# A change to a kernel

A Trainium2 kernel in raw Bass. Each change is traced through the code before it is run; then its result is given, and at the end why.

## The inputs

From the reference program:

~~~python
D_MODEL = 1024
BATCH = 1
SEQ = 256
DEPTH = 1
A_HEADS = 8
A_HEAD_DIM = 64
A_WIDTH = A_HEADS * A_HEAD_DIM
MOBA_BLOCK = 256
MOBA_TOPK = 3
MOBA_Q_CHUNK = 32
REL_BUCKETS = 32
REL_MAX_DIST = 128
B_HEADS = 8
B_HEAD_DIM = 64
B_WIDTH = B_HEADS * B_HEAD_DIM
DECAY_LORA = 64
AAA_LORA = 64
GATE_LORA = 160
GN_EPS = 64e-5
COL_A = 3 * A_WIDTH
COL_B = 3 * B_WIDTH + DECAY_LORA + AAA_LORA + GATE_LORA
COL_G = 2 * D_MODEL
TOTAL_IN = COL_A + COL_B + COL_G
PEER_HEADS = 8
PEER_NKEYS = 128
PEER_EXPERTS = PEER_NKEYS * PEER_NKEYS
PEER_TOPK = 16
PEER_QDIM = 256
PEER_HALF = PEER_QDIM // 2
PEER_CHUNK = 128
RMS_EPS = 1e-6
NEG = -1e30
kernel_name = 'moba_rwkv7_peer_hybrid'
_drawn_inputs = setup_inputs
def setup_inputs(seed: int = 0) -> dict:
    key = jax.random.key(seed)
    ks = jax.random.split(key, 26)
    f32 = jnp.float32
    L = DEPTH
    def nrm(k, shape, scale):
        return jax.random.normal(k, shape, f32) * scale
    ratio = jnp.arange(B_WIDTH, dtype=f32) / (B_WIDTH - 1)
    return {
        'x': nrm(ks[0], (BATCH, SEQ, D_MODEL), 1.0),
        'norm1_g': 1.0 + nrm(ks[1], (L, D_MODEL), 0.02),
        'w_in': nrm(ks[2], (L, D_MODEL, TOTAL_IN), D_MODEL ** -0.5),
        'rwkv_mu': jax.random.uniform(ks[3], (L, COL_B), f32),
        'w0': (-6.5 + 5.0 * ratio ** 0.85)[None, :] + nrm(ks[4], (L, B_WIDTH), 0.1),
        'w_lora_up': nrm(ks[5], (L, DECAY_LORA, B_WIDTH), 0.1),
        'a0': nrm(ks[6], (L, B_WIDTH), 0.1),
        'a_lora_up': nrm(ks[7], (L, AAA_LORA, B_WIDTH), AAA_LORA ** -0.5),
        'g_lora_up': nrm(ks[8], (L, GATE_LORA, B_WIDTH), GATE_LORA ** -0.5),
        'k_k': 0.85 + nrm(ks[9], (L, B_WIDTH), 0.05),
        'k_a': 1.0 + nrm(ks[10], (L, B_WIDTH), 0.05),
        'r_k': nrm(ks[11], (L, B_HEADS, B_HEAD_DIM), 0.1),
        'lnx_g': 1.0 + nrm(ks[12], (L, B_WIDTH), 0.02),
        'lnx_b': nrm(ks[13], (L, B_WIDTH), 0.02),
        'w_proj_a': nrm(ks[14], (L, A_WIDTH, D_MODEL), A_WIDTH ** -0.5),
        'w_proj_b': nrm(ks[15], (L, B_WIDTH, D_MODEL), B_WIDTH ** -0.5),
        'w_out': nrm(ks[16], (L, D_MODEL, D_MODEL), D_MODEL ** -0.5),
        'norm2_g': 1.0 + nrm(ks[17], (L, D_MODEL), 0.02),
        'peer_wq': nrm(ks[18], (L, D_MODEL, PEER_HEADS * PEER_QDIM), D_MODEL ** -0.5),
        'peer_subkeys': nrm(ks[19], (L, PEER_HEADS, 2, PEER_NKEYS, PEER_HALF), PEER_HALF ** -0.5),
        'peer_u': nrm(ks[20], (L, PEER_EXPERTS, D_MODEL), D_MODEL ** -0.5),
        'peer_v': nrm(ks[21], (L, PEER_EXPERTS, D_MODEL), 0.5),
        'rel_bias': nrm(ks[22], (A_HEADS, REL_BUCKETS), 0.5),
        'normf_g': 1.0 + nrm(ks[23], (D_MODEL,), 0.02),
    }
def setup_inputs(seed=0):
    import zlib
    import numpy as np
    out = dict(_drawn_inputs(seed))
    spreads = {}
    factors = {'lnx_g': 2.976, 'lnx_b': 2.873, 'normf_g': 2.902}
    for name, (base, spread) in spreads.items():
        noise = np.random.default_rng([zlib.crc32(name.encode()), seed]).standard_normal(out[name].shape)
        drawn = base * np.exp(spread * noise) if base else spread * noise
        out[name] = jnp.asarray(drawn.astype(out[name].dtype))
    for name, factor in factors.items():
        out[name] = (out[name] * factor).astype(out[name].dtype)
    return out
~~~

## The kernel

This version passes the check below. Parts that the changes do not touch are left out, as marked.

~~~python
import math
from contextlib import ExitStack
import concourse.bass as bass
from concourse import mybir
F32 = mybir.dt.float32
F32R = mybir.dt.float32r
BF16 = mybir.dt.bfloat16
U32 = mybir.dt.uint32
ALU = mybir.AluOpType
ACT = mybir.ActivationFunctionType
AX_X = mybir.AxisListType.X
P = 128
T = 256
NT = T // P
D = 1024
KT = D // P
HEADS = 8
HD = 64
W = HEADS * HD
CT = W // P
LORA = 64
GLORA = 160
NB_IN = 28
NB_GATE = 16
NKEYS = 128
TOPK = 16
RMS_EPS = 1e-6
GN_EPS = 64e-5
NEG = -1e30
LOWEST = -3.0e38
RAW = 4
HALF = NKEYS // 2
V_N1, V_N2, V_NF = 0, 8, 16
V_W0, V_A0, V_KK, V_KA, V_RK, V_LG, V_LB = 24, 28, 32, 36, 40, 44, 48
V_MU = 52
NMIX = 15
NVEC = V_MU + NMIX
C_ID, C_ONE, C_BLK, C_IOTA, C_M4, C_NM1, C_NM1T, C_LV = 0, 128, 256, 384, 512, 1024, 1152, 1280
LEVELS = [2, 4, 8, 16, 32, 64]
NCONST = C_LV + 128 * len(LEVELS)
def block_program(nc, x, w_in, w_proj, w_out, w_q, u_t, v_t, vecs, lora_wa, lora_g, rel_bias_t, bucket_onehot,
                  consts, subkeys_t, out):
    with ExitStack() as ctx:
        def sb(name, shape, dt=F32):
            return ctx.enter_context(nc.sbuf_tensor(name, shape, dt))
        def sem(name):
            return ctx.enter_context(nc.semaphore(name))
        arena_at = -(-nc.sbuf_base // 32) * 32
        arena = sb("arena", [P, P * T])
        xT = sb("xT", [P, KT, T])
        xh = sb("xh", [P, KT, T], F32R)
        xl = sb("xl", [P, KT, T], F32R)
        raw_at = -(-nc.sbuf_base // 32) * 32
        raw = sb("raw", [P, RAW, D])
        lo = nc.alloc_sbuf_tensor_at("lo", [P, RAW, D], F32R, offset=raw_at)
        hi = sb("hi", [P, RAW, D], F32R)
        con = sb("con", [P, NCONST])
        vec = sb("vec", [P, NVEC])
        i1T = sb("i1T", [P, T])
        i2T = sb("i2T", [P, T])
        gT = sb("gT", [P, T])
        oh1 = sb("oh1", [P, 2, 4, P])
        oh2 = sb("oh2", [P, 2, 4, P])
        small = sb("small", [P, 64])
        PS = ctx.enter_context(nc.psum_tensor("PS", [P, 8, 512], F32))
        bias_dram = nc.dram_tensor("bias_rows", [HEADS, P, 512], F32, kind="Internal").ap()
        ident = con[:, C_ID:C_ID + P]
        ones = con[:, C_ONE:C_ONE + P]
        blk = con[:, C_BLK:C_BLK + P]
        iota = con[:, C_IOTA:C_IOTA + P]
        mask4 = con[:, C_M4:C_M4 + 512]
        zeros = con[:, C_LV:C_LV + 256].bitcast(BF16)
        gh, gl = xh[:, 0:4, :], xl[:, 0:4, :]
        def area(a, n, *shape):
            v = arena[:, a:a + n]
            if len(shape) == 2:
                return v.rearrange("p (a b) -> p a b", b=shape[1])
            if len(shape) == 3:
                return v.rearrange("p (a b c) -> p a b c", b=shape[1], c=shape[2])
            return v
# ... lines 81 to 100 left out
        def slot(n):
            return area(R0 + 1024 * n, 1024, CT, T)
        gB, bonus, bh, kh, vtok = slot(0), slot(1), slot(4), slot(5), area(R0 + 6144, 1024, NT, W)
        KR = area(R0 + 2048, 2048, CT, 2, T)
# ... lines 105 to 108 left out
        E = area(R0 + 12288, CT * 2 * 129, CT, 2, 129)
# ... lines 110 to 113 left out
        X = area(R0 + 16384, 2048, 16, P)
        XT = area(R0 + 18432, 2048, 16, P)
# ... lines 116 to 118 left out
        ST = area(R0 + 24064, 256, CT, HD)
        osb, ocen, osq = area(R0 + 16384, 1024, CT, T), area(R0 + 17408, 1024, CT, T), area(R0 + 18432, 1024, CT, T)
        coef = area(0, P * T, P, T)
        qT = area(16384, 4096, 16, T)
        subk = area(20480, 2048, 16, P)
        S = area(22528, 4096, 2, 16, P)
        tv = area(26624, 512, 2, 256)
        ti = area(27136, 512, 2, 256).bitcast(U32)
        tif = area(27648, 512, 2, 256)
        cand = area(28160, 2048, HEADS, 256)
        eqt = area(30208, 2048, P, TOPK)
        bp = area(32256, 128).bitcast(U32)
        bpa = area(32384, 128).bitcast(U32)
        bpf = area(32512, 128)
        bvs = area(16384, 256, 2, P)
        i1s = area(16640, 256, 2, P)
        i2s = area(16896, 256, 2, P)
        landed = [sem(f"unit_landed{j}") for j in range(RAW)]
        hi_made = sem("hi_made")
        lo_dve = sem("lo_made_by_vector")
        lo_pool = sem("lo_made_by_gpsimd")
        unit_done = sem("unit_multiplied")
        act_evac = sem("act_evacuated")
        dve_evac = sem("dve_evacuated")
        dve_step = sem("dve_step")
        pe_step = sem("pe_step")
# ... lines 145 to 162 left out
        p1_ps, p1_sb, x_ps, x_sb = sem("p1_ps"), sem("p1_sb"), sem("x_ps"), sem("x_sb")
        g_ps, g_sb, sk_ps, sk_sb, st_ps, st_sb = (sem("g_ps"), sem("g_sb"), sem("sk_ps"), sem("sk_sb"), sem("st_ps"),
                                                  sem("st_sb"))
        o_ps, o_sb, mu_ps, cen_sb, var_ps, ob_made = (sem("o_ps"), sem("o_sb"), sem("mu_ps"), sem("cen_sb"),
                                                      sem("var_ps"), sem("ob_made"))
        y_made, h_made = sem("y_made"), sem("h_made")
        subk_in, score_ps, score_sb = sem("subk_in"), sem("score_ps"), sem("score_sb")
        shift_made, exp_made, picks_made, picks_ps, picks_sb = (sem("shift_made"), sem("exp_made"), sem("picks_made"),
                                                                sem("picks_ps"), sem("picks_sb"))
        hot_made, hot_ps, hot_dve, hot_act = sem("hot_made"), sem("hot_ps"), sem("hot_dve"), sem("hot_act")
        ge_made, coef_made, acc_open = sem("gelu_made"), sem("coef_made"), sem("acc_open")
        gh_made, gl_made, acc_done = sem("gh_made"), sem("gl_made"), sem("acc_done")
        zero_made = sem("zero_made")
        fin_ps, fin_sb, stored = sem("fin_ps"), sem("fin_sb"), sem("stored")
        U_IN, U_PROJ, U_OUT, U_Q, U_U, U_V = 0, 44, 52, 60, 76, 204
        U_END = 332
        block = ctx.enter_context(nc.Block())
        @block.sync
        def _(sp):
            def load(src, j):
                sp.dma_start(raw[:, j, :], src).then_inc(landed[j], 16)
            sp.dma_start(xin, x.rearrange("(n p) d -> p n d", p=P)).then_inc(x_in, 16)
            sp.dma_start(con[:], consts).then_inc(const_in, 16)
            sp.dma_start(vec[:], vecs).then_inc(const_in, 16)
            for j in range(RAW):
                load(w_in[j], j)
            with sp.Fori(1, U_PROJ // 4) as i:
                for j in range(RAW):
                    sp.wait_ge(unit_done, 4 * i + (j - 3))
                    load(w_in[4 * i + j], j)
            for dst, src in ((lwa, lora_wa), (lg0, lora_g[0:P]), (lg1[0:GLORA - P], lora_g[P:GLORA]),
                             (bonehot[0:33], bucket_onehot), (relb[0:32, 0:8], rel_bias_t)):
                sp.dma_start(dst, src).then_inc(lora_in, 16)
            for g in range(U_PROJ, U_OUT):
                sp.wait_ge(unit_done, g - 3)
                load(w_proj[g - U_PROJ], g % 4)
                if g == U_PROJ + 1:
                    sp.wait_ge(rows_sb, 1)
                    sp.dma_start(bias_dram, rowsb[0:HEADS, :].unsqueeze(1).to_broadcast([HEADS, P, 512])
                                 ).then_inc(rows_out, 16)
                    sp.wait_ge(rows_out, 16)
                    for qt, k0, nk in ((0, 0, P), (1, P, T)):
                        src = bass.AP(bias_dram.tensor, T - 1 - qt * P, [[511, P], [512 * P, HEADS], [1, nk]])
                        sp.dma_start(biasT[:, :, k0:k0 + nk], src).then_inc(bias_in, 16)
            for g in range(U_OUT, U_Q):
                sp.wait_ge(unit_done, g - 3)
                load(w_out[g - U_OUT], g % 4)
            with sp.Fori(0, 4) as i:
                for j in range(RAW):
                    sp.wait_ge(unit_done, 4 * i + (U_Q + j - 3))
                    load(w_q[4 * i + j], j)
            for j in range(RAW):
                sp.wait_ge(unit_done, U_U + j - 3)
                load(u_t[j], j)
            sp.wait_ge(h_made, 8)
            sp.dma_start(subk, subkeys_t).then_inc(subk_in, 16)
            with sp.Fori(1, 32) as i:
                for j in range(RAW):
                    sp.wait_ge(unit_done, 4 * i + (U_U + j - 3))
                    load(u_t[4 * i + j], j)
            for j in range(RAW):
                sp.wait_ge(unit_done, U_V + j - 3)
                load(v_t[j], j)
            with sp.Fori(1, 32) as i:
                for j in range(RAW):
                    sp.wait_ge(unit_done, 4 * i + (U_V + j - 3))
                    load(v_t[4 * i + j], j)
            for n in range(4):
                sp.wait_ge(fin_sb, n + 1)
                sp.dma_start(out.rearrange("(n p) d -> n p d", p=P)[n // 2, :, 512 * (n % 2):512 * (n % 2) + 512],
                             xin[:, n // 2, 512 * (n % 2):512 * (n % 2) + 512]).then_inc(stored, 16)
            sp.wait_ge(stored, 64)
        @block.tensor
        def _(pe):
            mm = nc.tensor.matmul
            def splits_ready(g, lo_sem, lo_count):
                pe.wait_ge(hi_made, g + 1)
                pe.wait_ge(lo_sem, lo_count)
            def product(ps, s, mh, ml, k0=0, k1=KT):
                for k in range(k0, k1):
                    c = slice(P * k, P * k + P)
                    mm(ps, hi[:, s, c], mh[:, k, :], start=(k == k0), stop=False)
                    mm(ps, hi[:, s, c], ml[:, k, :], start=False, stop=False)
                    last = mm(ps, lo[:, s, c], mh[:, k, :], start=False, stop=(k == k1 - 1))
                return last
            def sum_of_squares(n):
                pe.wait_ge(sq_made, n + 1)
                for k in range(KT):
                    last = mm(PS[:, 2, 0:T], ones, sq[:, k, :], start=(k == 0), stop=(k == KT - 1))
                last.then_inc(ss_made, 1)
# ... lines 253 to 263 left out
            with pe.Fori(0, U_PROJ // 4) as i:
                for j in range(4):
                    splits_ready(4 * i + j, lo_dve, 4 * i + (j + 1))
                    pe.wait_ge(act_evac, 4 * i + (j + 1))
                    product(PS[:, j % 2, 0:T], j, xh, xl).then_inc(unit_done, 1)
            evacs = U_PROJ
            pe.wait_ge(lora_in, 80)
            pe.wait_ge(dve_step, REL_ROW)
            mm(PS[0:8, 2, :], relb[0:33, 0:8], bonehot[0:33, :], start=True, stop=True).then_inc(rows_ps, 1)
            pe.wait_ge(act_evac, 2 + evacs)
            for n in range(NT):
                for c in range(CT):
# ... lines 276 to 305 left out
            for c in range(CT):
# ... lines 307 to 314 left out
                mm(PS[:, 5, 0:T], lg0[:, col], mix[:, 13, :], start=True, stop=False)
                mm(PS[:, 5, 0:T], lg1[0:32, col], mix[0:32, 14, :], start=False, stop=True).then_inc(lor_ps, 1)
            pe.wait_ge(kk_sq, 1)
            pe.wait_ge(oa_made, 2)
# ... lines 319 to 418 left out
            for g in range(U_PROJ, U_OUT):
                splits_ready(g, lo_pool, g - U_PROJ + 1)
                if g >= U_PROJ + 2:
                    pe.wait_ge(dve_evac, g - U_PROJ - 1)
                product(PS[:, g % 2, 0:T], g % 4, oh, ol, 0, 4)
                product(PS[:, g % 2, T:2 * T], g % 4, oh, ol, 4, 8).then_inc(unit_done, 1)
            pe.wait_ge(y_made, 8)
            for g in range(U_OUT, U_Q):
                splits_ready(g, lo_dve, g - 7)
                if g >= U_OUT + 2:
                    pe.wait_ge(h_made, g - U_OUT - 1)
                product(PS[:, g % 2, 0:T], g % 4, xh, xl).then_inc(unit_done, 1)
            sum_of_squares(1)
            pe.wait_ge(xn_made, 2)
            with pe.Fori(0, 4) as i:
                for j in range(4):
                    splits_ready(4 * i + (U_Q + j), lo_dve, 4 * i + (U_Q + j - 7))
                    pe.wait_ge(act_evac, 4 * i + (evacs + j + 1))
                    product(PS[:, j % 2, 0:T], j, xh, xl).then_inc(unit_done, 1)
            evacs += 16
            pe.wait_ge(act_evac, evacs + 2)
            pe.wait_ge(subk_in, 16)
            for m in range(8):
                n, q = m // 4, m % 4
                if m >= 4:
                    pe.wait_ge(score_sb, m - 3)
                for u in range(4 * q, 4 * q + 4):
                    last = mm(PS[:, 4 + m % 4, P * (u % 4):P * (u % 4) + P], qT[:, u, P * n:P * n + P], subk[:, u, :],
                              start=True, stop=True)
                last.then_inc(score_ps, 1)
            with pe.Fori(0, HALF // 4) as i:
                for j in range(4):
                    splits_ready(4 * i + (U_U + j), lo_pool, 4 * i + (8 + j + 1))
                    pe.wait_ge(act_evac, 4 * i + (evacs + j + 1))
                    product(PS[:, j % 2, 0:T], j, xh, xl).then_inc(unit_done, 1)
            evacs += HALF
            pe.wait_ge(picks_made, 1)
            pe.wait_ge(score_sb, 8)
            for b, src in ((2, i1s), (3, i2s), (4, bvs)):
                for n in range(NT):
                    last = nc.tensor.transpose(PS[:, b, P * n:P * n + P], src[:, n, :], ident)
                last.then_inc(picks_ps, 1)
            pe.wait_ge(picks_sb, 3)
            with pe.Fori(0, T // 8) as i:
                for f in range(2):
                    pe.wait_ge(hot_made, 2 * i + (f + 1))
                    pe.wait_ge(hot_dve, 2 * i + (f + 1))
                    pe.wait_ge(hot_act, 2 * i + (f + 1))
                    for k in range(4):
                        mm(PS[:, 5 + f, HALF * k:HALF * k + HALF], oh1[:, f, k, :], oh2[:, f, k, 0:HALF], start=True,
                           stop=True)
                        last = mm(PS[:, 2 + f, HALF * k:HALF * k + HALF], oh1[:, f, k, :], oh2[:, f, k, HALF:],
                                  start=True, stop=True)
                    last.then_inc(hot_ps, 1)
            with pe.Fori(0, HALF // 4) as i:
                for j in range(4):
                    splits_ready(4 * i + (U_U + HALF + j), lo_pool, 4 * i + (8 + HALF + j + 1))
                    pe.wait_ge(act_evac, 4 * i + (evacs + j + 1))
                    product(PS[:, j % 2, 0:T], j, xh, xl).then_inc(unit_done, 1)
            evacs += HALF
            pe.wait_ge(act_evac, evacs + 2)
            pe.wait_ge(zero_made, 1)
            for b in range(4):
                mm(PS[:, b, :], zeros[:, 0:P], zeros, start=True, stop=False, skip_group_check=True)
            with pe.Fori(0, NKEYS // 4) as i:
                for j in range(4):
                    splits_ready(4 * i + (U_V + j), lo_dve, 4 * i + (U_U + j - 7))
                    pe.wait_ge(gh_made, 4 * i + (j + 1))
                    pe.wait_ge(gl_made, 4 * i + (j + 1))
                    s = j
                    for k in range(KT):
                        o = PS[:, k // 2, T * (k % 2):T * (k % 2) + T]
                        c = slice(P * k, P * k + P)
                        mm(o, hi[:, s, c], gh[:, s, :], start=False, stop=False, skip_group_check=True)
                        mm(o, hi[:, s, c], gl[:, s, :], start=False, stop=False, skip_group_check=True)
                        last = mm(o, lo[:, s, c], gh[:, s, :], start=False, stop=False, skip_group_check=True)
                    last.then_inc(unit_done, 1)
            for b in range(4):
                mm(PS[:, b, :], zeros[:, 0:P], zeros, start=False, stop=True,
                   skip_group_check=True).then_inc(acc_done, 1)
            pe.wait_ge(h_made, 12)
            sum_of_squares(2)
            pe.wait_ge(xn_made, 3)
            for m in range(4):
                for k in range(4):
# ... lines 504 to 507 left out
        def _(act):
            def make_hi(G, j):
                act.wait_ge(landed[j], 16 * G + 16)
                nc.scalar.copy(hi[:, j, :], raw[:, j, :]).then_inc(hi_made, 1)
            def next_hi(G, j):
                make_hi(G if j < 2 else G + 1, (j + 2) % 4)
            def squares(n):
                act.wait_ge([xt_sb, h_made, h_made][n], [4, 8, 12][n])
                nc.scalar.activation(sq, xT[:], ACT.Square).then_inc(sq_made, 1)
                act.wait_ge(inv_made, n + 1)
                nc.scalar.activation(rstd, rstd, ACT.Sqrt).then_inc(root_made, 1)
# ... lines 519 to 521 left out
            with act.Fori(0, NB_IN // 4) as i:
                for j in range(4):
                    next_hi(i, j)
                    act.wait_ge(unit_done, 4 * i + (j + 1))
                    nc.scalar.copy(pT[:, 4 * i + j, :], PS[:, j % 2, 0:T]).then_inc(act_evac, 1)
            nc.scalar.preload_act_table(ACT.Sigmoid)
            with act.Fori(0, NB_GATE // 4) as i:
                for j in range(4):
                    next_hi(i + NB_IN // 4, j)
                    act.wait_ge(unit_done, 4 * i + (NB_IN + j + 1))
                    nc.scalar.activation(gates[:, 4 * i + j, :], PS[:, j % 2, 0:T], ACT.Sigmoid).then_inc(act_evac, 1)
            act.wait_ge(rows_ps, 1)
            nc.scalar.copy(rowsb[0:HEADS, :], PS[0:HEADS, 2, :]).then_inc(rows_sb, 1)
            for n in range(NT):
                act.wait_ge(vA_ps, n + 1)
                nc.scalar.copy(vtokA[:, n, :], PS[:, 3 + n, :]).then_inc(vA_sb, 1)
            act.wait_ge(mix_made, 1)
            nc.scalar.activation(mix[0:LORA, 12, :], mix[0:LORA, 12, :], ACT.Tanh).then_inc(lor_act, 1)
# ... lines 540 to 546 left out
            for h in range(HEADS):
                act.wait_ge(pt_ps, h + 1)
                nc.scalar.copy(PTs[:, h, :], PS[:, [0, 1, 5, 6][h % 4], 0:384]).then_inc(pt_sb, 1)
            act.wait_ge(oa_made, 2)
            for c in range(CT):
# ... lines 552 to 554 left out
                nc.scalar.activation(aB[:, c, :], PS[:, 1, 0:T], ACT.Sigmoid,
                                     bias=vec[:, V_A0 + c:V_A0 + c + 1]).then_inc(lor_sb, 1)
                nc.scalar.copy(gB[:, c, :], PS[:, 5, 0:T]).then_inc(lor_g, 1)
            act.wait_ge(kk_ss, 1)
            nc.scalar.activation(tmp.rearrange("p a b -> p (a b)"), PS[:, 3:5, :].rearrange("p a b -> p (a b)"),
# ... lines 560 to 569 left out
            for n, dst in enumerate((vtok[:, 0, :], vtok[:, 1, :], tokk, tokb)):
                act.wait_ge(tok_ps, n + 1)
                nc.scalar.copy(dst, PS[:, (0, 1, 3, 4)[n], :]).then_inc(tok_sb, 1)
            act.wait_ge(gn_inv, 1)
            nc.scalar.activation(osb, osb, ACT.Sqrt).then_inc(gn_root, 1)
            for g in range(U_PROJ, U_Q):
                next_hi(g // 4, g % 4)
            squares(1)
            with act.Fori(0, 4) as i:
                for j in range(4):
                    next_hi(i + U_Q // 4, j)
                    act.wait_ge(unit_done, 4 * i + (U_Q + j + 1))
                    nc.scalar.copy(qT[:, 4 * i + j, :], PS[:, j % 2, 0:T]).then_inc(act_evac, 1)
            for m in range(8):
                act.wait_ge(score_ps, m + 1)
                nc.scalar.copy(S[:, m // 4, 4 * (m % 4):4 * (m % 4) + 4, :].rearrange("p a b -> p (a b)"),
                               PS[:, 4 + m % 4, :]).then_inc(score_sb, 1)
            nc.scalar.preload_act_table(ACT.Gelu)
            with act.Fori(0, HALF // 4) as i:
                for j in range(4):
                    next_hi(i + U_U // 4, j)
                    act.wait_ge(unit_done, 4 * i + (U_U + j + 1))
                    nc.scalar.activation(coef[:, 4 * i + j, :], PS[:, j % 2, 0:T], ACT.Gelu).then_inc(act_evac, 1)
            act.wait_ge(shift_made, 2)
            nc.scalar.activation(bvs, bvs, ACT.Exp).then_inc(exp_made, 1)
            act.wait_ge(picks_ps, 3)
            act.sem_inc(hot_act, 2)
            with act.Fori(0, T // 8) as i:
                for f in range(2):
                    act.wait_ge(hot_ps, 2 * i + (f + 3))
                    nc.scalar.copy(coef[:, HALF:, bass.ds(8 * i + 4 * f, 4)],
                                   PS[:, 2 + f, 0:4 * HALF].rearrange("p (t k) -> p k t", t=4)).then_inc(hot_act, 1)
            nc.scalar.preload_act_table(ACT.Gelu)
            with act.Fori(0, HALF // 4) as i:
                for j in range(4):
                    next_hi(i + (U_U + HALF) // 4, j)
                    act.wait_ge(unit_done, 4 * i + (U_U + HALF + j + 1))
                    act.wait_ge(coef_made, 4 * i + (j + 1))
                    nc.scalar.activation(oh1[:, j % 2, 0:2, :].rearrange("p a b -> p (a b)"), PS[:, j % 2, 0:T],
                                         ACT.Gelu).then_inc(act_evac, 1)
            def v_unit(i, j, last=False):
                act.wait_ge(unit_done, 4 * i + (U_V + j - 3))
                nc.scalar.copy(gh[:, j, :], coef[:, 4 * i + j, :]).then_inc(gh_made, 1)
                if not last:
                    next_hi(i + U_V // 4, j)
            act.wait_ge(coef_made, HALF + 2)
            with act.Fori(0, NKEYS // 4 - 1) as i:
                for j in range(4):
                    v_unit(i, j)
            for j in range(4):
                v_unit(NKEYS // 4 - 1, j, j >= 2)
            squares(2)
        @block.gpsimd
        def _(pool):
            for g in range(U_PROJ, U_OUT):
                pool.wait_ge(hi_made, g + 1)
                nc.gpsimd.tensor_tensor(lo[:, g % 4, :], raw[:, g % 4, :], hi[:, g % 4, :].bitcast(F32),
                                        ALU.subtract).then_inc(lo_pool, 1)
            with pool.Fori(0, NKEYS // 4) as i:
                for j in range(4):
                    pool.wait_ge(hi_made, 4 * i + (U_U + j + 1))
                    nc.gpsimd.tensor_tensor(lo[:, j, :], raw[:, j, :], hi[:, j, :].bitcast(F32),
                                            ALU.subtract).then_inc(lo_pool, 1)
        @block.vector
        def _(dve):
            steps = [0]
            def link(ins):
                steps[0] += 1
                ins.then_inc(dve_step, 1)
                dve.wait_ge(dve_step, steps[0])
            V = nc.vector
            def make_lo(g, j):
                dve.wait_ge(hi_made, g)
                V.tensor_tensor(lo[:, j, :], raw[:, j, :], hi[:, j, :].bitcast(F32),
                                ALU.subtract).then_inc(lo_dve, 1)
            def per_channel(a):
                return vec[:, a:a + 1]
            def rms_scale(n, gain):
# ... lines 648 to 658 left out
                link(V.tensor_copy(xh[:], xn))
                V.tensor_tensor(xl[:], xn, xh[:].bitcast(F32), ALU.subtract).then_inc(xn_made, 1)
            V.memset(relb[0:64, :], NEG).then_inc(dve_step, 1)
            steps[0] += 1
# ... lines 663 to 668 left out
            with dve.Fori(0, U_PROJ // 4) as i:
                for j in range(4):
                    make_lo(4 * i + (j + 1), j)
            dve.wait_ge(act_evac, 2 + U_PROJ)
            dve.wait_ge(bias_in, 32)
            for h in range(HEADS):
# ... lines 675 to 693 left out
            def split_out(dst0, src):
                link(V.tensor_copy(oh[:, dst0[0]:dst0[1], :], src))
                return V.tensor_tensor(ol[:, dst0[0]:dst0[1], :], src, oh[:, dst0[0]:dst0[1], :].bitcast(F32),
                                       ALU.subtract)
# ... lines 698 to 752 left out
            def bcast4(a):
                return con[:, a:a + P].unsqueeze(1).to_broadcast([P, 4, P])
            def bank4(b):
                return PS[:, b, :].rearrange("p (a b) -> p a b", a=4)
# ... lines 757 to 774 left out
            for n in range(NT):
                dve.wait_ge(g_ps, n + 1)
                V.tensor_copy(Gs.rearrange("p (a b) -> p a b", a=2), PS[:, 0:3:2, 0:T]).then_inc(g_sb, 1)
                dve.wait_ge(sk_ps, n + 1)
                V.tensor_scalar(nSK[:, n, :], PS[:, 1, :], -1.0, None, ALU.mult).then_inc(sk_sb, 1)
                if n == 0:
                    dve.wait_ge(st_ps, 1)
# ... lines 782 to 813 left out
            for g in range(U_PROJ, U_OUT):
                k = g - U_PROJ
                dve.wait_ge(unit_done, g + 1)
                V.tensor_tensor(ya, PS[:, g % 2, 0:T], gates[:, k, :], ALU.mult)
                last = V.tensor_tensor(yb, PS[:, g % 2, T:2 * T], gates[:, KT + k, :], ALU.mult)
# ... lines 819 to 821 left out
                link(V.tensor_copy(xh[:, k, :], ya))
                V.tensor_tensor(xl[:, k, :], ya, xh[:, k, :].bitcast(F32), ALU.subtract).then_inc(y_made, 1)
                dve.wait_ge(y_made, k + 1)
            make_lo(U_OUT + 1, 0)
            make_lo(U_OUT + 2, 1)
            for g in range(U_OUT, U_Q):
                if g < U_Q - 2:
                    make_lo(g + 3, (g + 2) % 4)
                k = g - U_OUT
                dve.wait_ge(unit_done, g + 1)
                V.tensor_tensor(xT[:, k, :], xT[:, k, :], PS[:, g % 2, 0:T], ALU.add).then_inc(h_made, 1)
            dve.wait_ge(h_made, 8)
# ... lines 834 to 837 left out
            for n in range(NT):
                dve.wait_ge(score_sb, 8)
                def top16(values, vals, idx):
                    N = len(values)
# ... lines 842 to 866 left out
                for side, dst in ((0, i1s), (1, i2s)):
# ... lines 868 to 872 left out
                    link(V.tensor_tensor(eqt, bpf.unsqueeze(2).to_broadcast([P, P, TOPK]),
                                         iota[:, 0:TOPK].unsqueeze(1).to_broadcast([P, P, TOPK]), ALU.is_equal))
                    e4 = eqt.rearrange("p (h k) j -> p h k j", h=HEADS)
                    link(V.tensor_tensor(e4, e4, ti4[:, :, side, :].unsqueeze(2).to_broadcast([P, HEADS, TOPK, TOPK]),
                                         ALU.mult))
                    link(V.tensor_reduce(dst[:, n, :], eqt, AX_X, ALU.add))
                b3 = bvs[:, n, :].rearrange("p (h k) -> p h k", k=TOPK)
                V.tensor_copy(small[:, 0:8].unsqueeze(2), b3[:, :, 0:1]).then_inc(dve_step, 1)
                steps[0] += 1
# ... lines 882 to 884 left out
            dve.wait_ge(exp_made, 1)
            b4 = bvs.rearrange("p n (h k) -> p (n h) k", k=TOPK)
            link(V.tensor_reduce(small[:, 0:16], b4, AX_X, ALU.add))
            link(V.reciprocal(small[:, 16:32], small[:, 0:16]))
            V.tensor_tensor(b4, b4, small[:, 16:32].unsqueeze(2).to_broadcast([P, 16, TOPK]),
                            ALU.mult).then_inc(picks_made, 1)
            for b, dst in ((2, i1T), (3, i2T), (4, gT)):
                dve.wait_ge(picks_ps, b - 1)
                V.tensor_copy(dst[:], PS[:, b, 0:T]).then_inc(picks_sb, 1)
            dve.wait_ge(picks_sb, 3)
            def one_hots(i, f):
                dve.wait_ge(hot_ps, 2 * i + (f + 1))
                for k in range(4):
                    t = 8 * i + (4 * f + k)
                    V.tensor_scalar(oh1[:, f, k, :], iota, i1T[:, bass.ds(t, 1)], gT[:, bass.ds(t, 1)], ALU.is_equal,
                                    ALU.mult)
                    last = V.tensor_scalar(oh2[:, f, k, :], iota, i2T[:, bass.ds(t, 1)], None, ALU.is_equal)
                last.then_inc(hot_made, 1)
            def apply_gates(i, f):
                dve.wait_ge(hot_ps, 2 * i + (f + 3))
                c = coef[:, 0:HALF, bass.ds(8 * i + 4 * f, 4)]
                V.tensor_tensor(c, PS[:, 5 + f, 0:4 * HALF].rearrange("p (t k) -> p k t", t=4), c,
                                ALU.mult).then_inc(hot_dve, 1)
            dve.sem_inc(hot_dve, 2)
            dve.wait_ge(act_evac, 2 + U_PROJ + 16 + HALF)
            one_hots(0, 0)
            one_hots(0, 1)
            with dve.Fori(0, T // 8 - 1) as i:
                for f in range(2):
                    apply_gates(i, f)
                    one_hots(i + 1, f)
            for f in range(2):
                apply_gates(T // 8 - 1, f)
            dve.wait_ge(hot_act, 2 + T // 4)
            dve.sem_inc(coef_made, 2)
            with dve.Fori(0, HALF // 4) as i:
                for j in range(4):
                    dve.wait_ge(act_evac, 4 * i + (U_PROJ + 16 + HALF + j + 3))
                    c = coef[:, 4 * i + (HALF + j), :]
                    V.tensor_tensor(c, c, oh1[:, j % 2, 0:2, :].rearrange("p a b -> p (a b)"), ALU.mult).then_inc(coef_made, 1)
            with dve.Fori(0, NKEYS // 4) as i:
                for j in range(4):
                    make_lo(4 * i + (U_V + j + 1), j)
                    dve.wait_ge(gh_made, 4 * i + (j + 1))
                    V.tensor_tensor(gl[:, j, :], coef[:, 4 * i + j, :], gh[:, j, :].bitcast(F32),
                                    ALU.subtract).then_inc(gl_made, 1)
            for b in range(4):
                dve.wait_ge(acc_done, b + 1)
                V.tensor_tensor(xT[:, 2 * b:2 * b + 2, :], xT[:, 2 * b:2 * b + 2, :],
                                PS[:, b, :].rearrange("p (a b) -> p a b", a=2), ALU.add).then_inc(h_made, 1)
            dve.wait_ge(h_made, 12)
            rms_scale(2, V_NF)
            for m in range(4):
                dve.wait_ge(fin_ps, m + 1)
                V.tensor_copy(xin[:, m // 2, 512 * (m % 2):512 * (m % 2) + 512], PS[:, 4 + m, :]).then_inc(fin_sb, 1)
REL_ROW = 1
def chunk_head(m):
    return m // 8, HD * (m % 8 // 4), m % 4
def shape_constants(np):
# ... lines 944 to 946 left out
    c[:, C_ONE:C_ONE + P] = 1
    c[:, C_BLK:C_BLK + P] = r[:, None] // HD == r[None, :] // HD
    c[:, C_IOTA:C_IOTA + P] = r[None, :]
    strict, incl = r[None, :] > r[:, None], r[None, :] >= r[:, None]
    for n, m in enumerate((strict, incl, strict, incl)):
        c[:, C_M4 + P * n:C_M4 + P * n + P] = m
    def lower_left(n):
        t, s = r[:, None], r[None, :]
        return (t // (2 * n) == s // (2 * n)) & (t // n % 2 == 1) & (s // n % 2 == 0)
# ... lines 956 to 971 left out
def kernel(**inputs):
# ... lines 973 to 977 left out
    def units(w):
        n = w.shape[1] // P
        return _np.ascontiguousarray(w.reshape(KT, P, n, P).transpose(2, 1, 0, 3)).reshape(n, P, D)
    def cols(a):
        return a.reshape(-1, P).T
# ... lines 983 to 1011 left out
    for name, a in arrays.items():
        a = _np.ascontiguousarray(a)
        sent[f"in_{name}"] = a
        args.append(nc.dram_tensor(f"in_{name}", a.shape, _mybir.dt.from_np(a.dtype), kind="ExternalInput").ap())
    args.append(nc.dram_tensor("out_0", (T, D), F32, kind="ExternalOutput").ap())
# ... lines 1017 to 1020 left out
~~~

## The check

Each version is built for the chip and then run in the instruction-level simulator with its race detector on. The run must end, and the outputs must be finite and agree with the reference within bounds. A version can fail by a data race, a semaphore race, a deadlock, NaN or inf, wrong values, a read of memory that it has not written, or a refusal by the build. The simulator fills memory that was never written with NaN and refuses most reads of bytes that still belong to an earlier tile.

## Change 1, to the kernel above

~~~diff
--- before.py
+++ after.py
@@ -30,6 +30,7 @@
 LOWEST = -3.0e38
 RAW = 4
 HALF = NKEYS // 2
+PICKS_AT = 12
 V_N1, V_N2, V_NF = 0, 8, 16
 V_W0, V_A0, V_KK, V_KA, V_RK, V_LG, V_LB = 24, 28, 32, 36, 40, 44, 48
 V_MU = 52
@@ -61,6 +62,7 @@
         gT = sb("gT", [P, T])
         oh1 = sb("oh1", [P, 2, 4, P])
         oh2 = sb("oh2", [P, 2, 4, P])
+        gt = sb("gt", [P, 2, T])
         small = sb("small", [P, 64])
         PS = ctx.enter_context(nc.psum_tensor("PS", [P, 8, 512], F32))
         bias_dram = nc.dram_tensor("bias_rows", [HEADS, P, 512], F32, kind="Internal").ap()
@@ -130,9 +132,8 @@
         bp = area(32256, 128).bitcast(U32)
         bpa = area(32384, 128).bitcast(U32)
         bpf = area(32512, 128)
-        bvs = area(16384, 256, 2, P)
-        i1s = area(16640, 256, 2, P)
-        i2s = area(16896, 256, 2, P)
+        bvs, i1s, i2s = (con[:, C_M4 + 256 * n:C_M4 + 256 * n + 256].rearrange("p (a b) -> p a b", b=P)
+                         for n in range(3))
         landed = [sem(f"unit_landed{j}") for j in range(RAW)]
         hi_made = sem("hi_made")
         lo_dve = sem("lo_made_by_vector")
@@ -169,13 +170,14 @@
         subk_in, score_ps, score_sb = sem("subk_in"), sem("score_ps"), sem("score_sb")
         shift_made, exp_made, picks_made, picks_ps, picks_sb = (sem("shift_made"), sem("exp_made"), sem("picks_made"),
                                                                 sem("picks_ps"), sem("picks_sb"))
-        hot_made, hot_ps, hot_dve, hot_act = sem("hot_made"), sem("hot_ps"), sem("hot_dve"), sem("hot_act")
-        ge_made, coef_made, acc_open = sem("gelu_made"), sem("coef_made"), sem("acc_open")
+        hot_made = sem("hot_made")
+        hot_ps = sem("gates_made")
+        gates_used = sem("gates_used")
+        coef_made = sem("coef_made")
         gh_made, gl_made, acc_done = sem("gh_made"), sem("gl_made"), sem("acc_done")
         zero_made = sem("zero_made")
         fin_ps, fin_sb, stored = sem("fin_ps"), sem("fin_sb"), sem("stored")
         U_IN, U_PROJ, U_OUT, U_Q, U_U, U_V = 0, 44, 52, 60, 76, 204
-        U_END = 332
         block = ctx.enter_context(nc.Block())
         @block.sync
         def _(sp):
@@ -446,37 +448,36 @@
                     last = mm(PS[:, 4 + m % 4, P * (u % 4):P * (u % 4) + P], qT[:, u, P * n:P * n + P], subk[:, u, :],
                               start=True, stop=True)
                 last.then_inc(score_ps, 1)
-            with pe.Fori(0, HALF // 4) as i:
-                for j in range(4):
-                    splits_ready(4 * i + (U_U + j), lo_pool, 4 * i + (8 + j + 1))
-                    pe.wait_ge(act_evac, 4 * i + (evacs + j + 1))
-                    product(PS[:, j % 2, 0:T], j, xh, xl).then_inc(unit_done, 1)
-            evacs += HALF
+            def expert_unit(i, j):
+                splits_ready(4 * i + (U_U + j), lo_pool, 4 * i + (8 + j + 1))
+                pe.wait_ge(act_evac, 4 * i + (evacs + j + 1))
+                product(PS[:, j % 2, 0:T], j, xh, xl).then_inc(unit_done, 1)
+            with pe.Fori(0, PICKS_AT) as i:
+                for j in range(4):
+                    expert_unit(i, j)
             pe.wait_ge(picks_made, 1)
             pe.wait_ge(score_sb, 8)
             for b, src in ((2, i1s), (3, i2s), (4, bvs)):
                 for n in range(NT):
                     last = nc.tensor.transpose(PS[:, b, P * n:P * n + P], src[:, n, :], ident)
                 last.then_inc(picks_ps, 1)
+            with pe.Fori(PICKS_AT, HALF // 4) as i:
+                for j in range(4):
+                    expert_unit(i, j)
             pe.wait_ge(picks_sb, 3)
-            with pe.Fori(0, T // 8) as i:
-                for f in range(2):
-                    pe.wait_ge(hot_made, 2 * i + (f + 1))
-                    pe.wait_ge(hot_dve, 2 * i + (f + 1))
-                    pe.wait_ge(hot_act, 2 * i + (f + 1))
+            with pe.Fori(HALF // 4, NKEYS // 4) as i:
+                for j in range(4):
+                    expert_unit(i, j)
+                    n = 4 * i + (j - HALF)
+                    pe.wait_ge(hot_made, n + 1)
+                    pe.wait_ge(gates_used, n + 1)
                     for k in range(4):
-                        mm(PS[:, 5 + f, HALF * k:HALF * k + HALF], oh1[:, f, k, :], oh2[:, f, k, 0:HALF], start=True,
-                           stop=True)
-                        last = mm(PS[:, 2 + f, HALF * k:HALF * k + HALF], oh1[:, f, k, :], oh2[:, f, k, HALF:],
+                        last = mm(PS[:, 2 + j % 2, P * k:P * k + P], oh1[:, j % 2, k, :], oh2[:, j % 2, k, :],
                                   start=True, stop=True)
                     last.then_inc(hot_ps, 1)
-            with pe.Fori(0, HALF // 4) as i:
-                for j in range(4):
-                    splits_ready(4 * i + (U_U + HALF + j), lo_pool, 4 * i + (8 + HALF + j + 1))
-                    pe.wait_ge(act_evac, 4 * i + (evacs + j + 1))
-                    product(PS[:, j % 2, 0:T], j, xh, xl).then_inc(unit_done, 1)
-            evacs += HALF
+            evacs += NKEYS
             pe.wait_ge(act_evac, evacs + 2)
+            pe.wait_ge(gates_used, HALF + 2)
             pe.wait_ge(zero_made, 1)
             for b in range(4):
                 mm(PS[:, b, :], zeros[:, 0:P], zeros, start=True, stop=False, skip_group_check=True)
@@ -485,13 +486,12 @@
                     splits_ready(4 * i + (U_V + j), lo_dve, 4 * i + (U_U + j - 7))
                     pe.wait_ge(gh_made, 4 * i + (j + 1))
                     pe.wait_ge(gl_made, 4 * i + (j + 1))
-                    s = j
                     for k in range(KT):
                         o = PS[:, k // 2, T * (k % 2):T * (k % 2) + T]
                         c = slice(P * k, P * k + P)
-                        mm(o, hi[:, s, c], gh[:, s, :], start=False, stop=False, skip_group_check=True)
-                        mm(o, hi[:, s, c], gl[:, s, :], start=False, stop=False, skip_group_check=True)
-                        last = mm(o, lo[:, s, c], gh[:, s, :], start=False, stop=False, skip_group_check=True)
+                        mm(o, hi[:, j, c], gh[:, j, :], start=False, stop=False, skip_group_check=True)
+                        mm(o, hi[:, j, c], gl[:, j, :], start=False, stop=False, skip_group_check=True)
+                        last = mm(o, lo[:, j, c], gh[:, j, :], start=False, stop=False, skip_group_check=True)
                     last.then_inc(unit_done, 1)
             for b in range(4):
                 mm(PS[:, b, :], zeros[:, 0:P], zeros, start=False, stop=True,
@@ -585,39 +585,38 @@
                 nc.scalar.copy(S[:, m // 4, 4 * (m % 4):4 * (m % 4) + 4, :].rearrange("p a b -> p (a b)"),
                                PS[:, 4 + m % 4, :]).then_inc(score_sb, 1)
             nc.scalar.preload_act_table(ACT.Gelu)
-            with act.Fori(0, HALF // 4) as i:
+            with act.Fori(0, PICKS_AT) as i:
                 for j in range(4):
                     next_hi(i + U_U // 4, j)
                     act.wait_ge(unit_done, 4 * i + (U_U + j + 1))
                     nc.scalar.activation(coef[:, 4 * i + j, :], PS[:, j % 2, 0:T], ACT.Gelu).then_inc(act_evac, 1)
             act.wait_ge(shift_made, 2)
             nc.scalar.activation(bvs, bvs, ACT.Exp).then_inc(exp_made, 1)
-            act.wait_ge(picks_ps, 3)
-            act.sem_inc(hot_act, 2)
-            with act.Fori(0, T // 8) as i:
-                for f in range(2):
-                    act.wait_ge(hot_ps, 2 * i + (f + 3))
-                    nc.scalar.copy(coef[:, HALF:, bass.ds(8 * i + 4 * f, 4)],
-                                   PS[:, 2 + f, 0:4 * HALF].rearrange("p (t k) -> p k t", t=4)).then_inc(hot_act, 1)
             nc.scalar.preload_act_table(ACT.Gelu)
-            with act.Fori(0, HALF // 4) as i:
-                for j in range(4):
-                    next_hi(i + (U_U + HALF) // 4, j)
-                    act.wait_ge(unit_done, 4 * i + (U_U + HALF + j + 1))
-                    act.wait_ge(coef_made, 4 * i + (j + 1))
-                    nc.scalar.activation(oh1[:, j % 2, 0:2, :].rearrange("p a b -> p (a b)"), PS[:, j % 2, 0:T],
-                                         ACT.Gelu).then_inc(act_evac, 1)
-            def v_unit(i, j, last=False):
+            with act.Fori(PICKS_AT, HALF // 4) as i:
+                for j in range(4):
+                    next_hi(i + U_U // 4, j)
+                    act.wait_ge(unit_done, 4 * i + (U_U + j + 1))
+                    nc.scalar.activation(coef[:, 4 * i + j, :], PS[:, j % 2, 0:T], ACT.Gelu).then_inc(act_evac, 1)
+            with act.Fori(HALF // 4, NKEYS // 4) as i:
+                for j in range(4):
+                    next_hi(i + U_U // 4, j)
+                    act.wait_ge(unit_done, 4 * i + (U_U + j + 1))
+                    act.wait_ge(coef_made, 4 * i + (j + 1 - HALF))
+                    nc.scalar.activation(gt[:, j % 2, :], PS[:, j % 2, 0:T], ACT.Gelu).then_inc(act_evac, 1)
+            def make_gh(i, j):
                 act.wait_ge(unit_done, 4 * i + (U_V + j - 3))
-                nc.scalar.copy(gh[:, j, :], coef[:, 4 * i + j, :]).then_inc(gh_made, 1)
-                if not last:
+                nc.scalar.copy(gh[:, j % 4, :], coef[:, 4 * i + j, :]).then_inc(gh_made, 1)
+            act.wait_ge(coef_made, HALF + 2)
+            make_gh(0, 0)
+            make_gh(0, 1)
+            with act.Fori(0, NKEYS // 4 - 1) as i:
+                for j in range(4):
+                    make_gh(i, j + 2)
                     next_hi(i + U_V // 4, j)
-            act.wait_ge(coef_made, HALF + 2)
-            with act.Fori(0, NKEYS // 4 - 1) as i:
-                for j in range(4):
-                    v_unit(i, j)
-            for j in range(4):
-                v_unit(NKEYS // 4 - 1, j, j >= 2)
+            for j in range(2):
+                make_gh(NKEYS // 4 - 1, j + 2)
+                next_hi(U_V // 4 + NKEYS // 4 - 1, j)
             squares(2)
         @block.gpsimd
         def _(pool):
@@ -892,42 +891,44 @@
                 dve.wait_ge(picks_ps, b - 1)
                 V.tensor_copy(dst[:], PS[:, b, 0:T]).then_inc(picks_sb, 1)
             dve.wait_ge(picks_sb, 3)
-            def one_hots(i, f):
-                dve.wait_ge(hot_ps, 2 * i + (f + 1))
+            V.memset(coef[:, HALF:, :], 1.0).then_inc(coef_made, 2)
+            def one_hots(i, j):
+                dve.wait_ge(hot_ps, 4 * i + (j + 1))
                 for k in range(4):
-                    t = 8 * i + (4 * f + k)
-                    V.tensor_scalar(oh1[:, f, k, :], iota, i1T[:, bass.ds(t, 1)], gT[:, bass.ds(t, 1)], ALU.is_equal,
-                                    ALU.mult)
-                    last = V.tensor_scalar(oh2[:, f, k, :], iota, i2T[:, bass.ds(t, 1)], None, ALU.is_equal)
+                    t = 16 * i + (4 * j + k)
+                    V.tensor_scalar(oh1[:, j % 2, k, :], iota, i1T[:, bass.ds(t, 1)], gT[:, bass.ds(t, 1)],
+                                    ALU.is_equal, ALU.mult)
+                    last = V.tensor_scalar(oh2[:, j % 2, k, :], iota, i2T[:, bass.ds(t, 1)], None, ALU.is_equal)
                 last.then_inc(hot_made, 1)
-            def apply_gates(i, f):
-                dve.wait_ge(hot_ps, 2 * i + (f + 3))
-                c = coef[:, 0:HALF, bass.ds(8 * i + 4 * f, 4)]
-                V.tensor_tensor(c, PS[:, 5 + f, 0:4 * HALF].rearrange("p (t k) -> p k t", t=4), c,
-                                ALU.mult).then_inc(hot_dve, 1)
-            dve.sem_inc(hot_dve, 2)
-            dve.wait_ge(act_evac, 2 + U_PROJ + 16 + HALF)
+            def coefficients(i, j):
+                n = 4 * i + j
+                dve.wait_ge(hot_ps, n + 3)
+                dve.wait_ge(coef_made, n + 2)
+                c = coef[:, :, bass.ds(4 * n, 4)]
+                V.tensor_tensor(c, PS[:, 2 + j % 2, :].rearrange("p (t k) -> p k t", t=4), c,
+                                ALU.mult).then_inc(gates_used, 1)
+                dve.wait_ge(act_evac, n + (2 + U_PROJ + 16 + HALF + 1))
+                dve.wait_ge(gates_used, n + 3)
+                c = coef[:, n + HALF, :]
+                V.tensor_tensor(c, c, gt[:, j % 2, :], ALU.mult).then_inc(coef_made, 1)
+            dve.sem_inc(gates_used, 2)
             one_hots(0, 0)
             one_hots(0, 1)
-            with dve.Fori(0, T // 8 - 1) as i:
-                for f in range(2):
-                    apply_gates(i, f)
-                    one_hots(i + 1, f)
-            for f in range(2):
-                apply_gates(T // 8 - 1, f)
-            dve.wait_ge(hot_act, 2 + T // 4)
-            dve.sem_inc(coef_made, 2)
-            with dve.Fori(0, HALF // 4) as i:
-                for j in range(4):
-                    dve.wait_ge(act_evac, 4 * i + (U_PROJ + 16 + HALF + j + 3))
-                    c = coef[:, 4 * i + (HALF + j), :]
-                    V.tensor_tensor(c, c, oh1[:, j % 2, 0:2, :].rearrange("p a b -> p (a b)"), ALU.mult).then_inc(coef_made, 1)
+            dve.wait_ge(act_evac, 2 + U_PROJ + 16 + HALF)
+            with dve.Fori(0, T // 16 - 1) as i:
+                for j in range(4):
+                    coefficients(i, j)
+                    one_hots(i, j + 2)
+            for j in range(4):
+                coefficients(T // 16 - 1, j)
+                if j < 2:
+                    one_hots(T // 16 - 1, j + 2)
             with dve.Fori(0, NKEYS // 4) as i:
                 for j in range(4):
-                    make_lo(4 * i + (U_V + j + 1), j)
                     dve.wait_ge(gh_made, 4 * i + (j + 1))
                     V.tensor_tensor(gl[:, j, :], coef[:, 4 * i + j, :], gh[:, j, :].bitcast(F32),
                                     ALU.subtract).then_inc(gl_made, 1)
+                    make_lo(4 * i + (U_V + j + 1), j)
             for b in range(4):
                 dve.wait_ge(acc_done, b + 1)
                 V.tensor_tensor(xT[:, 2 * b:2 * b + 2, :], xT[:, 2 * b:2 * b + 2, :],
~~~

### Trace

1. Hunks in order.
 - New constant `PICKS_AT = 12`.
 - New SBUF tensor `gt` [P, 2, 256].
 - `bvs, i1s, i2s` move from the arena to `con` columns 512..1279.
 - Semaphores `hot_dve`, `hot_act`, `ge_made` and `acc_open` go; `gates_used` comes; `U_END` goes.
 - PE: U units run as 48, transposes, 16, then 64 interleaved with gate products in banks 2/3 at full width.
 - ACT: `Exp` after 48 units, upper Gelu into `gt`, `make_gh` two units ahead.
 - DVE: memset of upper `coef`, new `one_hots` and `coefficients`, and `gl` before `make_lo`.

2. Space, in bytes per partition: arena 131072, xT/xh/xl 24576, raw and hi 32768 (lo shares raw), con 2048·4 = 8192, vec about 288, i1T/i2T/gT 3072, oh1/oh2 8192, small 256. The sum is 208416. `gt` adds 2048, giving 210464. The Trainium skill's SBUF page gives about 208 KiB usable, so about 2,400 remain. It fits unless the starting base is large.

3. Do the new `con` slices hit live constants? `C_M4 + 256*3` = 1280 = `C_LV`, so `zeros` (1280..1535), `ident`, `ones` and `iota` are untouched. The slices cover mask4, NM1 and NM1T, which serve the chunked recurrence. DVE writes picks only after `dve.wait_ge(score_sb, 8)`, and PE issues scores after all recurrence work. `chunk` uses in left-out lines are not visible, but nothing printed after scores reads these masks. Each slice is contiguous [P, 2, 128] F32, so `bvs.rearrange("p n (h k) -> p (n h) k")` still has the same form.

4. Removed names: no printed line still uses `U_END`, `ge_made`, `acc_open`, `hot_dve` or `hot_act`. `hot_ps` keeps its Python name. The old `apply_gates` waited for `2*i+f+3`, so two starting increments of `hot_ps` sit in left-out lines.

5. PE units. For U unit n the wait is `act_evac >= 60+n+1`. With two initial counts this means units up to n-2 are evacuated, which frees bank n%2. It runs unbroken for n = 0..127. `lo_pool >= 8+n+1` also continues unbroken. Afterward `evacs = 188` and the wait is 190 = 2+60+128.

6. Can the move of `Exp` lock up? PE stops after unit 47 for `picks_made`. That needs DVE past `exp_made`, which needs ACT past its unit 47, which needs PE unit 47 only. ACT's next step, unit 48, waits on PE, while `Exp` is already issued. No cycle. Transposes into banks 2, 3 and 4 follow `score_sb >= 8`, and bank 2/3 reuse follows `picks_sb >= 3`.

7. Memset `coef[:, HALF:, :]` covers arena 16384..32767: qT, subk, S and the routing scratch. `picks_sb >= 3` follows the transposes, which follow the scores in PE order, and MATMULs complete in program order by the tensor page. ACT's S writes are covered by `score_sb`. DVE scratch reads shown use `link`; the part in `top16` is partly left out. `bvs` and the index rows no longer lie in that range. ACT units 48..63 write only `coef` rows below 64. Disjoint.

8. `then_inc(coef_made, 2)` on an engine instruction: the Trainium skill's overview says compute semaphores increment by 1. Is 2 a refusal? Printed code uses `sem_inc(..., 2)` for sequencer steps and 16 on DMAs; the form on a memset is new. Neither the code nor a tool message shows a refusal of a larger value here, so this stays a residual risk.

9. Gate products, upper index n = 4i+j-64.
 - n=0 (i=16, j=0): needs `hot_made >= 1`, `gates_used >= 1`; `sem_inc(gates_used, 2)` supplies the latter.
 - n=2: `gates_used >= 3` means coefficients(0) has read bank 2.
 - n=63: needs `hot_made >= 64`, `gates_used >= 64`, so read 61 is done.
 Columns `P*k..` for k=0..3 fill one 512-column bank. Each start is on disjoint columns and nothing accumulates, so clearing bits does no harm. Banks 0/1 belong to PE/ACT, 2/3 to PE/DVE, with the waits separating them.

10. `one_hots`: m=0,1 before the loop; the loop i=0..14 issues m=4i+j+2, so 2..61; the tail issues 62 and 63. Token t = 16i+4j+k is 4m+k, last 255. The wait `hot_ps >= m+1` means product m-2 has finished reading the buffers m%2, given the initial two. The parity of j+2 equals j's.

11. `coefficients(n)`: `hot_ps >= n+3` is product n done. `coef_made >= n+2` is the memset plus coefficients up to n-1, ordering the same-engine read after write. The first multiply increments `gates_used` to n+3, then `wait_ge(gates_used, n+3)` orders the overlapping second multiply. The `act_evac` wait is n+127 = 2+60+64+n+1, upper unit n in `gt`. At n=0 it is 127, at n=63 it is 190. Before the first one, `act_evac >= 126` puts all lower Gelu rows in place.

12. Values: an upper row starts at 1, is multiplied by `gt` for all tokens once, and each four-token column gets its gates once, before or after. Products commute, so each entry becomes gate times Gelu. Lower rows get Gelu times gate. Shapes agree: `(t k) -> k t` is [P, 128, 4], same as `coef[:, :, ds(4n,4)]`. One PSUM input only, as the PSUM page demands.

13. `gt` reuse: ACT for n waits `coef_made >= n+1`; the memset gives two, so coefficients up to n-2 are done, the last reader of `gt[n%2]`. Cycle check at n: ACT n needs coefficients n-2, which needs product n-2 and ACT n-2; PE unit n needs ACT n-2; one_hots(n) follows coefficients(n-2). All dependencies go backward.

14. V phase. `gh`/`gl` alias `xh`/`xl`, read by U units. ACT's `coef_made >= 66` implies coefficients(63), hence ACT unit 127, hence PE's last U product. For V unit m, `unit_done >= 201+m` says V unit m-4 is finished with slot m%4. make_gh covers m=0,1, then 2..125, then 126,127. PE's m-4 needed `gl_made`, so DVE's read of the old `gh` is over too. `gl` m follows `gh_made >= m+1`, inheriting that order.

15. Do `next_hi` and the new order block? At iteration m ACT waits V unit m-2 for `gh`, then the load of m+2, which itself waits for `unit_done` 203+m, the same point. `hi` m was made in iteration m-2, right after `gh` m. DVE does `gl` m, then `make_lo` m, neither needing PE m. The tail makes hi for units 330 and 331, the last. `lo_dve` totals are unchanged.

16. Opening of banks 0..3 by the zero matmuls: `act_evac >= 190` clears banks 0/1, and `gates_used >= 66` = 2+64 clears banks 2/3. `zero_made` comes from left-out code, and `zeros` is not overlapped.

17. Weighing: no fault was found. The riskiest new access is the multiply of `coef[:, :, ds(4n,4)]` crossing rows that ACT and DVE also write; `dve.wait_ge(act_evac, 2 + U_PROJ + 16 + HALF)` and `dve.wait_ge(coef_made, n + 2)` close it. Residual doubts are the increment of 2 on the memset and left-out uses of the masks. The forecast is a pass.

Verdict before the run: it passes the check (chance of passing: 86 in 100).

### Result

The version passed the check.

## Why change 1 passed

A near version failed with a data race:

~~~text
PsumBankConflict: PSUM bank conflict (core 0): PE WRITE(PS) and the earlier DVE READ(PS) both use PSUM bank 2, partitions 0-31, and nothing orders them: the earlier instruction is DVE instruction #1250 and engine PE is only synchronized with DVE instructions through #1249.
Prior Instruction I-4353 : DVE TensorTensor wait:S[coef_made]>=64 out=[dt.float32@arena_set+248:[[32768, 128], [256, 128], [1, 4]]] in=[dt.float32@PS_set+1024:[[4096, 128], [1, 128], [128, 4]], dt.float32@arena_set+248:[[32768, 128], [256, 128], [1, 4]]] op=AluOpType.mult  update:S[gates_used]++1
[cut]
~~~

From that version to this one:

~~~diff
--- before.py
+++ after.py
@@ -478,4 +478,5 @@
             evacs += NKEYS
             pe.wait_ge(act_evac, evacs + 2)
+            pe.wait_ge(gates_used, HALF + 2)
             pe.wait_ge(zero_made, 1)
             for b in range(4):
~~~

The easiest place to break is the reopening of PSUM banks 0 to 3 for the V phase. In the new schedule DVE alone reads the gate products in banks 2 and 3, through `coefficients`. The older wait, `pe.wait_ge(act_evac, evacs + 2)`, is at 190 and proves only that ACT finished upper unit 63. That unit needed `act.wait_ge(coef_made, 4 * i + (j + 1 - HALF))` at 64. The memset supplies 2 of those counts, so only coefficients 0 to 61 are proved done. Reads 62 (bank 2) and 63 (bank 3) stay open.

`pe.wait_ge(gates_used, HALF + 2)` waits for 66, which is 2 from `sem_inc` plus all 64 gate reads.

The near version lacks only that line. Its message names a DVE read with `S[coef_made]>=64` at `arena_set+248`. That is n + 2 = 64 and 4n = 248, so n = 62, read from `PS_set+1024`, bank 2. PE was synchronized one DVE instruction short of it. The PE write is likely the zero matmul on bank 2, since the message does not print it.

The message names the missing order. The Trainium skill's PSUM page states that two engines may not touch one bank and quadrant at once, so without the wait a collision on a chip is possible (not run).

Before the change ACT itself evacuated banks 2 and 3 ahead of its upper Gelu units, and DVE's bank 5 and 6 reads were not in the reopened banks.

The trace in hindsight. The forecast was right. Step 16 decided it: "`gates_used >= 66` = 2+64 clears banks 2/3", which is exactly the line the near version lacked. Step 13 already held the reason that `act_evac` is too weak: the ACT unit for n proves coefficients only up to n-2. Step 17 ranked the `coef` multiply as the riskiest access, while the near run broke at the bank reopening.

The pass settles for this build the doubt of step 8 about `then_inc(coef_made, 2)` on a memset, and the space doubt of step 2. Steps 3, 4, 7 and 16 rested partly on left-out lines: other mask uses, the starting counts of `hot_ps`, `top16`, and the source of `zero_made`. The passing run raised no fault there.

To carry over. When a change moves the last read of a PSUM bank to another engine, recount what the waits before the bank's next write prove about that engine's final reads. An evacuation count from an engine running up to two units ahead can leave the last two reads open.
